# Two-layer modulated trunk: feed-forward, attention with causal convolution, feed-forward

A Trainium2 kernel in Tile, and a series of changes to it. Each change is traced through the code, then its result is given.

The kernel keeps the activations as eight fp32 tiles `x` and runs, for each of two layers, `ffn`, `mixer` and `ffn` again. The sync queue loads weights, ScalarE and VectorE split each fp32 block into a high and a low F32R half, and TensorE adds three products per block into six `acc` banks; most first feed-forward products go through seven combined block products. `Tail.add` multiplies each result by a gate column of `fin` and adds it to `x`. The modulation values are sums of `w_ada` rows against `cb`: the first ones are made just before and in `side_by_side`, and later ones wait in the list `jobs`, which `next_job` pops between matmul groups. Data dependencies between tile accesses and the release of tagged slots order the engines, and the position of each Python call decides which write a read follows.

## The inputs

The reference program's inputs, by name, type and shape:

~~~text
x: float32 [1, 512, 1024]
c: float32 [1, 1024]
w_ada: float32 [2, 1024, 9216]
b_ada: float32 [2, 9216]
norm_g: float32 [2, 3, 1024]
w_in: float32 [2, 1024, 3072]
q_norm_g: float32 [2, 64]
k_norm_g: float32 [2, 64]
conv_w: float32 [2, 3, 512]
conv_b: float32 [2, 512]
w_out: float32 [2, 1024, 1024]
ffn_w1: float32 [2, 2, 1024, 5632]
ffn_w2: float32 [2, 2, 2816, 1024]
~~~

## The kernel

This version passes the check below.

~~~python
import math
from contextlib import ExitStack, nullcontext
import numpy as np
import concourse.bass as bass
import concourse.tile as tile
from concourse import mybir
from concourse._compat import with_exitstack
F32 = mybir.dt.float32
F32R = mybir.dt.float32r
BF16 = mybir.dt.bfloat16
I32 = mybir.dt.int32
AF = mybir.ActivationFunctionType
ALU = mybir.AluOpType
AX = mybir.AxisListType
D = 1024
S = 512
DEPTH = 2
KD = D // 128
HEADS = 8
HD = 64
DFF = 2816
NF = DFF // 128
EPS = 1e-6
NEG = -1e30
NP = NF // 2
PARTS = ((0, 4), (4, 4), (8, 3))
MIXER = (("heads", 0), ("heads", 1), ("conv", 0), ("heads", 2), ("heads", 3), ("conv", 1), ("conv", 2), ("conv", 3))
SUMMED = 1536
ROOTED = 2560
DRAINED = 3328
PACE = 768
LATER = 2048
EARLY = 128
AHEAD = 2
LOADED = 2
SUMS = 2
MOVING = {2: 0, 1: 1, 3: 2, 5: 3, 7: 4, 6: 5, 4: 6, 11: 1, 12: 0, 13: 1, 14: 0, 21: 6, 22: 2, 23: 6, 24: 2}
SPLIT = 3
HALVES = (slice(0, 256), slice(256, 512))
def _units(t):
    for l in range(DEPTH):
        for s in range(3):
            if s == 1:
                for kind, n in MIXER:
                    if kind == "heads":
                        for u in range(4):
                            yield ("qkv", l, n, u), t["w_qkv"][l, n, u], 768
                    else:
                        for c in (2, 1, 0):
                            yield ("gcu", l, n, c), t["w_gcu"][l, n, c], D
                for j in range(KD):
                    yield ("out", l, j), t["w_out"][l, j], D
                continue
            which = s // 2
            for group in _ffn_order():
                for u in group:
                    if u[0] == "part":
                        p = u[1]
                        for j in range(KD):
                            src = t["w2a"][l, which, p, j] if p < 2 else t["w2b"][l, which, j]
                            yield ("w2", l, which, p, j), src, 2 * PARTS[p][1] * 128
                    elif u[1] < 20:
                        yield ("w1", l, which, *u), t["w1"][l, which, u[0]], D
def _ffn_order():
    order = [[(0, 11), (0, 12)], [(0, 13), (0, 14)], [(0, 21), (0, 22)], [(0, 23), (0, 24)], [(1, 1), (1, 2)]]
    ends = [p0 + n - 1 for p0, n in PARTS]
    for n in range(1, NP - 2):
        order += [[(n, 5)], [(n, 6)]]
        if n - 1 in ends:
            order += [[("part", ends.index(n - 1))]]
        order += [[u] for u in ((n + 1, 1), (n, 7), (n + 1, 2), (n, 4), (n, 3))]
    n, m = NP - 2, NP - 1
    order += [[u] for u in ((n, 5), (n, 6), (m, 1), (n, 7), (m, 2), (m, 5), (m, 6), (n, 4), (m, 7), (n, 3), (m, 4),
                            (m, 3))]
    return order + [[("part", len(PARTS) - 1)]]
@with_exitstack
def trunk(ctx: ExitStack, tc: tile.TileContext, t: dict):
    nc = tc.nc
    PSUM = bass.MemoryType.PSUM
    base = ctx.enter_context(tc.tile_pool(name="base", bufs=1))
    wp = ctx.enter_context(tc.tile_pool(name="wp", bufs=1))
    tmp = ctx.enter_context(tc.tile_pool(name="tmp", bufs=1))
    psum = ctx.enter_context(tc.tile_pool(name="psum", bufs=1, space=PSUM))
    def acc_bank():
        return psum.tile([128, 512], F32, name="acc", tag="acc", bufs=6)
    def tp_bank(dt=F32):
        return psum.tile([128, 512], dt, name="tp", tag="tp", bufs=2)
    s_bank = acc_bank
    def half_kb(name):
        return tmp.tile([128, S], F32, name=name, tag="ev", bufs=8)
    def sums():
        return tmp.tile([128, S], F32, name="ssq", tag="ssq", bufs=1)
    cb = base.tile([128, D], F32, name="cb")
    x = [base.tile([128, S], F32, name=f"x{j}") for j in range(KD)]
    par = base.tile([128, t["par"].shape[1]], F32, name="par")
    b_ada = par[:, 0:144].rearrange("p (l s m j) -> p l s m j", l=DEPTH, s=3, m=3)
    norm_g = par[:, 144:192].rearrange("p (l s j) -> p l s j", l=DEPTH, s=3)
    conv_w = par[:, 192:216].rearrange("p (l j k) -> p l j k", l=DEPTH, j=4)
    conv_b = par[:, 216:224].rearrange("p (l j) -> p l j", l=DEPTH)
    ident = base.tile([128, 128], F32, name="ident")
    mask = base.tile([128, 512], F32, name="mask")
    identr = base.tile([128, 128], F32R, name="identr")
    ones = base.tile([128, 1], F32, name="ones")
    nc.vector.memset(ones, 1.0)
    row = base.tile([1, 128], F32, name="row")
    nc.vector.memset(row, 1.0)
    qkg = base.tile([128, DEPTH, 4, HD], F32, name="qkg")
    def late_constants():
        nc.sync.dma_start(mask, t["mask"])
        nc.sync.dma_start(qkg.rearrange("p l q h -> p (l q h)"), t["qkg"].to_broadcast([128, DEPTH * 4 * HD]))
        nc.vector.tensor_copy(identr, ident)
        for l in range(DEPTH):
            nc.vector.tensor_scalar(qkg[:, l, 0:2], qkg[:, l, 0:2], HD ** -0.5, None, op0=ALU.mult)
    def raw_tile():
        return wp.tile([128, 1024], F32, name="raw", tag="raw", bufs=5)
    def load(src, n=1024):
        raw = raw_tile()[:, :n]
        nc.sync.dma_start(raw, src)
        return raw
    def halves(key, raw, n=1024):
        pool, bufs = place.get(key, (wp, 4))
        hi = pool.tile([128, 1024], F32R, name="whi", tag="whi", bufs=bufs)[:, :n]
        lo = pool.tile([128, 1024], F32R, name="wlo", tag="wlo", bufs=bufs)[:, :n]
        nc.scalar.activation(hi, raw, AF.Copy)
        nc.vector.tensor_tensor(out=lo, in0=raw, in1=hi.bitcast(F32), op=ALU.subtract)
        return hi, lo
    order = list(_units(t))
    loaded, fetched = {}, []
    blocks = {}
    sum_pool = []
    def add_block(out, src):
        nc.gpsimd.dma_start(out, src, accum_op=ALU.add)
    def load_unit(key, src, n):
        if key[0] != "w1":
            return load(src, n)
        b11, b12, b21, b22 = (src[b] for b in range(4))
        pair, which = key[:4], key[4]
        if which > 10:
            return load(src[which - 11])
        b = blocks.setdefault(pair, {})
        if which == 1:
            b[11] = sum_pool[0].tile([128, 1024], F32, name="left", tag="left", bufs=3)
            nc.sync.dma_start(b[11], b11)
            return b[11]
        if which == 5:
            b["sum"] = sum_pool[0].tile([128, 1024], F32, name="sum", tag="sum", bufs=2)
            nc.sync.dma_start(b["sum"], b21)
            add_block(b["sum"], b22)
            return b["sum"]
        if which == 2:
            b[12] = load(b12)
            return b[12]
        return load(b22) if which == 4 else None
    def split_unit(key, raw, src, n):
        if key[0] != "w1" or key[4] > 10:
            return halves(key, raw, n)
        pair, which = key[:4], key[4]
        b = blocks[pair]
        if which == 6:
            raw = b.pop("sum")
        elif which == 7:
            raw = b.pop(11)
        elif which == 3:
            raw = blocks.pop(pair)[12]
        out = halves(key, raw)
        if which == 1:
            nc.scalar.activation(raw, raw, AF.Copy, scale=-1.0)
        elif which == 5:
            nc.vector.tensor_tensor(out=raw, in0=raw, in1=b[11], op=ALU.add)
            add_block(b[11], src[2])
        elif which == 6:
            nc.vector.tensor_tensor(out=b[12], in0=b[12], in1=raw, op=ALU.subtract)
        return out
    place = {}
    lead = [AHEAD, LOADED, SUMS]
    hold = [len(order)]
    def fetch(upto):
        for i in range(min(upto + lead[1] + lead[2], len(order))):
            key, src, n = order[i]
            if i not in loaded and (i < upto + lead[1] or key[0] == "w1" and key[4] == 5):
                loaded[i] = load_unit(key, src, n)
        for i in range(len(fetched), min(upto, hold[0])):
            key, src, n = order[i]
            fetched.append(split_unit(key, loaded[i], src, n))
            loaded[i] = None
    used = [0]
    def weights(*key):
        i = used[0]
        used[0] += 1
        assert order[i][0] == key, (order[i][0], key)
        fetch(i + 1 + lead[0])
        return fetched[i]
    steps = []
    def after(columns, step):
        steps.append([columns, step])
    def tick(columns):
        if steps:
            steps[0][0] -= columns
            while steps and steps[0][0] <= 0:
                over, step = steps.pop(0)
                step()
                if steps:
                    steps[0][0] += over
    def flush():
        while steps:
            steps.pop(0)[1]()
    def bulk(out, a, b, first, last):
        product(out, a, b, first, last)
        tick(out.shape[-1])
    def product(out, a, b, first, last):
        nc.tensor.matmul(out, a[0], b[0], start=first, stop=False)
        nc.tensor.matmul(out, a[0], b[1], start=False, stop=False)
        nc.tensor.matmul(out, a[1], b[0], start=False, stop=last)
    def shared_bulk(out, a, b, first):
        for i, (p, q) in enumerate(((a[0], b[0]), (a[0], b[1]), (a[1], b[0]))):
            nc.tensor.matmul(out, p, q, start=first and i == 0, stop=i == 2, skip_group_check=True)
        tick(out.shape[-1])
    mods = {}
    def mod_tile(l, s):
        raw = base.tile([128, 3, KD], F32, name=f"mod{l}{s}")
        fin = base.tile([128, 3, KD], F32, name=f"fin{l}{s}")
        mods[l, s] = raw, fin
        return raw, fin
    def ada_load(l, s, m, j):
        w = wp.tile([128, D], F32, name="ada", tag="ada", bufs=2)
        nc.sync.dma_start(w, t["w_ada"][l, (s * 3 + m) * KD + j])
        return w
    def ada_job(w, l, s, m, j):
        raw, _ = mods[l, s]
        nc.vector.scalar_tensor_tensor(w, w, 1.0, cb, op0=ALU.mult, op1=ALU.mult,
                                       accum_out=raw[:, m, j:j + 1])
    def ada_norm(l, s, j):
        raw, fin = mods[l, s]
        nc.vector.tensor_tensor(out=fin[:, 0:2, j], in0=raw[:, 0:2, j], in1=b_ada[:, l, s, 0:2, j], op=ALU.add)
        nc.vector.scalar_tensor_tensor(fin[:, 1, j], fin[:, 1, j], 1.0, norm_g[:, l, s, j],
                                       op0=ALU.add, op1=ALU.mult)
    def ada_gate(l, s):
        raw, fin = mods[l, s]
        nc.vector.tensor_tensor(out=fin[:, 2], in0=raw[:, 2], in1=b_ada[:, l, s, 2], op=ALU.add)
        if s != 1:
            nc.vector.tensor_scalar(fin[:, 2], fin[:, 2], 0.5, None, op0=ALU.mult)
    jobs = []
    ended = []
    ready = []
    def next_job(n=1):
        for _ in range(n):
            if jobs:
                fetch_job(2)
                f, args = jobs.pop(0)
                w = ready.pop(0)
                with tc.issue_after(ended[0].ins) if ended else nullcontext():
                    f(*w, *args)
    def fetch_job(n):
        for f, args in jobs[len(ready):n]:
            ready.append([ada_load(*args)] if f is ada_job else [])
    def later(l, s):
        def gate(l, s):
            for j in range(KD):
                jobs.append((ada_job, (l, s, 2, j)))
            jobs.append((ada_gate, (l, s)))
        def norm(l, s):
            mod_tile(l, s)
            for j in range(KD):
                for m in range(2):
                    jobs.append((ada_job, (l, s, m, j)))
            jobs.append((ada_norm, (l, s, slice(0, KD))))
        if s == 0:
            gate(l, 0 if l == 0 else 1)
            if l == 0:
                norm(l, 1)
                gate(l, 1)
            norm(l, 2)
            if l > 0:
                gate(l, 2)
        elif l + 1 < DEPTH:
            gate(l, 2)
            norm(l + 1, 0)
            gate(l + 1, 0)
            norm(l + 1, 1)
    def rsqrt(ss, n, inv):
        def small(dt=F32):
            return tmp.tile([128, 8], dt, name="sm", tag="sm", bufs=24)[:, :n]
        def product(p, q):
            o = small()
            nc.vector.tensor_tensor(out=o, in0=p, in1=q, op=ALU.mult)
            return o
        def line(p, k, c, dt=F32):
            o = small(dt)
            nc.vector.tensor_scalar(o, p, k, c, op0=ALU.mult, op1=ALU.add)
            return o
        def joined(p, c, q, op):
            o = small()
            nc.vector.scalar_tensor_tensor(o, p, c, q, op0=op, op1=ALU.mult)
            return o
        a = line(ss, inv, EPS)
        y = line(a.bitcast(I32), -0.5, float(0x5F1FFFF9), I32).bitcast(F32)
        k = 0.703952253
        y = joined(joined(product(y, y), -k, a, ALU.mult), k * 2.38924456, y, ALU.add)
        e = product(product(y, y), a)
        return joined(product(line(e, 0.375, -1.25), e), 1.875, y, ALU.add)
    def squares(acc, j, cols):
        if j == 0:
            nc.scalar.activation(acc[:, cols], x[j][:, cols], AF.Square)
            return
        sq = half_kb("sq")[:, :cols.stop - cols.start]
        nc.scalar.activation(sq, x[j][:, cols], AF.Square)
        nc.vector.tensor_tensor(out=acc[:, cols], in0=acc[:, cols], in1=sq, op=ALU.add)
    def inv_rms(acc, n):
        ss = tp_bank()
        for i in range(n):
            nc.tensor.matmul(ss[:, i:i + 1], acc[:, i * 128:(i + 1) * 128], ones, start=(i == 0), stop=(i == n - 1),
                             skip_group_check=True)
        return rsqrt(ss[:, 0:n], n, 1.0 / D)
    def spread(r, rb=None):
        n = r.shape[-1]
        rb = tp_bank() if rb is None else rb
        for i in range(n):
            nc.tensor.transpose(rb[:, i * 128:(i + 1) * 128], r[:, i:i + 1].to_broadcast([128, 128]), ident)
        return rb[:, :n * 128]
    def new_h():
        two = [base.tile([128, 14 * S], F32R, name="h", tag="h", bufs=2) for _ in range(2)]
        return [two[k // 2][:, k % 2 * 7 * S:(k % 2 + 1) * 7 * S] for k in range(KD // 2)] + two
    def plain(h):
        hh = [h[k // 2][:, k % 2 * 1024:k % 2 * 1024 + 512] for k in range(KD)]
        hl = [h[k // 2][:, k % 2 * 1024 + 512:k % 2 * 1024 + 1024] for k in range(KD)]
        return hh, hl
    def moving(h, k, which):
        o = MOVING[which] * 512
        return h[k][:, o:o + 256], h[k][:, o + 256:o + 512]
    def scaled(z, l, s, rb, cols, j):
        nc.vector.scalar_tensor_tensor(z, x[j][:, cols], mods[l, s][1][:, 1, j:j + 1], rb, op0=ALU.mult, op1=ALU.mult)
    def shifted(hi, lo, l, s, z, j):
        shift = mods[l, s][1][:, 0, j:j + 1]
        nc.scalar.activation(hi, z, AF.Identity, bias=shift)
        nc.vector.scalar_tensor_tensor(lo, z, shift, hi.bitcast(F32), op0=ALU.add, op1=ALU.subtract)
    def modulate(h, l, s, rb, cols, j):
        hh, hl = plain(h)
        z = half_kb("z")[:, :cols.stop - cols.start]
        scaled(z, l, s, rb, cols, j)
        shifted(hh[j][:, cols], hl[j][:, cols], l, s, z, j)
    class Blocks:
        def __init__(self, l, s, h, pool, first):
            self.l, self.s, self.h, self.pool = l, s, h, pool
            self.first = [v.rearrange("p (k i n) -> p k i n", k=2, i=2) for v in first]
            self.late = {}
            self.made = set()
        def shift(self, out, z, j):
            nc.scalar.activation(out, z, AF.Identity, bias=mods[self.l, self.s][1][:, 0, j:j + 1])
        def early(self, rb, k):
            z = half_kb("z").rearrange("p (i n) -> p i n", i=2)
            v = self.first[k // 2][:, k % 2]
            for i, j in enumerate((2 * k + 1, 2 * k)):
                scaled(z[:, i], self.l, self.s, rb, HALVES[0], j)
                self.shift(v[:, i], z[:, i], j)
            to = self.h[k][:, 0:1024].rearrange("p (c i n) -> p c i n", c=2, i=2)
            split(to[:, :, 0], to[:, :, 1], v)
        def put(self, two, which, v):
            o = MOVING[which] * 512
            to = self.h[KD // 2 + two].rearrange("p (k c) -> p k c", k=2)[:, :, o:o + 512]
            split(to[:, :, 0:256], to[:, :, 256:512], v)
        def combine(self, out, a, b):
            nc.vector.tensor_tensor(out=out, in0=a, in1=b, op=ALU.subtract)
        def second(self, rb, two):
            b12, b22 = [self.pool.tile([128, S], F32, name="tv", tag="tv", bufs=4)
                        .rearrange("p (k n) -> p k n", k=2) for _ in range(2)]
            for i, v in enumerate((b12, b22)):
                for k in range(2):
                    j = 4 * two + 2 * k + i
                    scaled(v[:, k], self.l, self.s, rb, HALVES[1], j)
                    self.shift(v[:, k], v[:, k], j)
                self.put(two, 21 + i, v)
            self.late[two] = b12, b22, half_kb("t").rearrange("p (k n) -> p k n", k=2)
            self.made.update((p, two) for p in (21, 22, 23, 24, 3))
        def t1(self, two):
            b12, b22, t = self.late[two]
            self.combine(t, b12, self.first[two][:, :, 1])
            self.put(two, 5, t)
            self.made.add((5, two))
        def t2(self, two):
            b12, b22, t = self.late[two]
            self.combine(t, b22, t)
            self.put(two, 6, t)
            self.made.add((6, two))
        def t3(self, two):
            b12, b22, t = self.late[two]
            self.combine(b12, b12, b22)
            self.put(two, 7, b12)
            self.made.add((7, two))
        def t4(self, two):
            b12, b22, t = self.late[two]
            self.combine(t, self.first[two][:, :, 0], t)
            self.put(two, 4, t)
            self.made.add((4, two))
    def split(hi, lo, v):
        nc.scalar.activation(hi, v, AF.Copy)
        return nc.vector.tensor_tensor(out=lo, in0=v, in1=hi.bitcast(F32), op=ALU.subtract)
    class Tail:
        blocks = []
        def __init__(self, l, s):
            self.l, self.s = l, s
            self.nl, self.ns = (l, s + 1) if s < 2 else (l + 1, 0)
            self.last = self.nl == DEPTH
            if not self.last:
                self.acc = sums()
        def add(self, j, ps, cols, done):
            gate = mods[self.l, self.s][1][:, 2, j:j + 1]
            nc.vector.scalar_tensor_tensor(x[j][:, cols], ps, gate, x[j][:, cols], op0=ALU.mult, op1=ALU.add)
            if done and self.last:
                nc.sync.dma_start(t["out"][j][:, cols], x[j][:, cols])
            elif done:
                squares(self.acc, j, cols)
        def run(self, ks, key, done, pool=None, side_by_side=0, late=None, then=None):
            ws = {}
            n = len(ks) + (late is not None)
            def products(ps, j, cols, which):
                for i in which:
                    a = [w[:, i * 128:(i + 1) * 128] for w in ws[j]]
                    bulk(ps, a, [v[:, cols] for v in ks[i]], i == 0, i == n - 1)
            def part(j, cols):
                ps = acc_bank()[:, :cols.stop - cols.start]
                products(ps, j, cols, range(n))
                self.add(j, ps, cols, done)
            full = KD - SPLIT if done else KD
            j0 = 0
            if side_by_side:
                banks = [acc_bank() for _ in range(2)]
                for j in range(2):
                    ws[j] = weights(*key, j)
                    products(banks[j], j, slice(0, S), range(n - side_by_side))
                if late:
                    ks.append(late())
                for j in range(2):
                    products(banks[j], j, slice(0, S), range(n - side_by_side, n))
                    self.add(j, banks[j], slice(0, S), done)
                if then:
                    then()
                j0 = 2
            for j in range(j0, full):
                if not done:
                    next_job()
                ws[j] = weights(*key, j)
                part(j, slice(0, S))
                if not done and j < KD - 1:
                    next_job()
            if full == KD:
                return None
            for j in range(full, KD):
                ws[j] = weights(*key, j)
            fetch(used[0] + (4 if key[0] == "out" else 4 - SPLIT))
            h = blocks = None
            if not self.last:
                h = new_h()
                blocks = Blocks(self.nl, self.ns, h, *pool()) if self.ns != 1 else None
            def norm(cols):
                r = []
                after(SUMMED, lambda: r.append(inv_rms(self.acc[:, cols], 2)))
                after(SUMMED if blocks and cols.start else ROOTED, lambda: r.append(spread(r[0])))
                return r
            def change(half, r):
                for j in range(KD):
                    after(EARLY, lambda j=j: modulate(h, self.nl, self.ns, r[1], HALVES[half], j))
            r = None
            for cols in HALVES:
                for j in range(full, KD):
                    part(j, cols)
                if self.last:
                    continue
                flush()
                r = norm(cols)
                if cols.start:
                    continue
                if blocks:
                    for k in range(KD // 2):
                        after(EARLY, lambda k=k, r=r: blocks.early(r[1], k))
                else:
                    change(0, r)
            if blocks:
                self.blocks[:] = [blocks]
                for two in range(2):
                    after(EARLY, lambda two=two: blocks.second(r[1], two))
                for step in (blocks.t1, blocks.t2, blocks.t3):
                    for two in range(2):
                        after(LATER, lambda step=step, two=two: step(two))
            elif not self.last:
                change(1, r)
            return h
    def evacuation(l, which, hid_pool):
        banks, sums_of = {}, {}
        hid = {}
        waiting = []
        def opened():
            while waiting:
                in_halves(*waiting.pop(0))
        def silu(v):
            nc.scalar.activation(v, v, AF.Silu)
        def added(n, i, bank):
            v = sums_of[n, i]
            nc.vector.tensor_tensor(out=v, in0=bank, in1=v, op=ALU.add)
            return v
        def copied(n, i):
            sums_of[n, i] = half_kb("ev")
            nc.scalar.activation(sums_of[n, i], banks[n, "a"], AF.Copy)
        def hidden(n, half, gate, up):
            v = half_kb("hid")
            nc.vector.tensor_tensor(out=v, in0=up, in1=gate, op=ALU.mult)
            if hid_pool:
                in_halves(n, half, v)
            else:
                waiting.append((n, half, v))
        def in_halves(n, half, v):
            if n not in hid:
                hp = hid_pool[0]
                hid[n] = [hp.tile([128, 2, S], F32R, name=m, tag=m, bufs=PARTS[0][1]) for m in ("hidh", "hidl")]
            a, b = [z[:, :, HALVES[half]] for z in hid[n]]
            ended[:] = [split(a, b, v.rearrange("p (f n) -> p f n", f=2))]
        def done(n, p):
            if p == 1:
                copied(n, 1)
            elif p == 2:
                silu(added(n, 1, banks.pop((n, "b"))))
            elif p == 6:
                copied(n, 2)
            elif p == 7:
                copied(n, 3)
                added(n, 3, banks[n, "c"])
            elif p == 4:
                hidden(n, 0, sums_of.pop((n, 1)), banks.pop((n, "a")))
            elif p == 3:
                gate = added(n, 2, banks.pop((n, "c")))
                silu(gate)
                hidden(n, 1, gate, sums_of.pop((n, 3)))
                sums_of.pop((n, 2))
            elif p in (12, 22):
                sums_of[n, p] = half_kb("ev")
                nc.scalar.activation(sums_of[n, p], banks.pop((n, BANKS[p])), AF.Silu)
            elif p in (14, 24):
                hidden(n, p // 20, sums_of.pop((n, p - 2)), banks.pop((n, BANKS[p])))
        return banks, done, hid, opened
    BANKS = {1: "a", 6: "a", 7: "a", 4: "a", 2: "b", 5: "c", 3: "c",
             11: 11, 12: 11, 13: 21, 14: 21, 21: 12, 22: 12, 23: 22, 24: 22}
    kept = {}
    class Feed:
        def __init__(self, l, which, h, group, banks):
            self.h, self.group, self.banks = h, group, banks
            self.opened = set()
            self.ws = []
            for n, p in group:
                if p == 11:
                    hold[0] = used[0] + 4
                self.ws.append(kept.pop(p) if p > 20 else weights("w1", l, which, n, p))
                if 10 < p < 20:
                    kept[p + 10] = self.ws[-1]
                if p in (1, 2, 5, 11, 13, 21, 23):
                    banks[n, BANKS[p]] = acc_bank()
                    self.opened.add((n, p))
        def step(self, k):
            for (n, p), w in zip(self.group, self.ws):
                while (2 < p < 10 or p > 20) and (p, k // 2) not in Tail.blocks[0].made:
                    steps.pop(0)[1]()
                for f in range(2):
                    o = (f * 4 + k) * 128
                    shared_bulk(self.banks[n, BANKS[p]][:, f * 256:f * 256 + 256], [v[:, o:o + 128] for v in w],
                                moving(self.h, k, p), (n, p) in self.opened and k == f == 0)
    def feed(l, which, h, group, banks, done):
        f = Feed(l, which, h, group, banks)
        for k in range(KD // 2):
            f.step(k)
        for n, p in group:
            done(n, p)
        if group[-1][1] > 20:
            release(group[-1][1] == 24)
    def release(last):
        if last:
            hold[0] = len(order)
            for two in range(2):
                after(LATER, lambda two=two: Tail.blocks[0].t4(two))
        else:
            hold[0] += 2
        fetch(used[0] + (AHEAD if last else 2))
    def ffn(l, s, h, carried, groups=()):
        which = s // 2
        tail = Tail(l, s)
        later(l, s)
        pool = []
        banks, done, hid, opened = evacuation(l, which, pool)
        todo = _ffn_order()
        if groups:
            todo = todo[groups[1]:]
            groups[0](banks, done)
        while todo[0][0] != (1, 4):
            feed(l, which, h, todo.pop(0), banks, done)
        flush()
        carried.close()
        stack = ExitStack()
        pool.append(stack.enter_context(tc.tile_pool(name="hid", bufs=1)))
        opened()
        for at, group in enumerate(todo):
            if group[0][0] != "part":
                feed(l, which, h, group, banks, done)
                if group[0][1] in (7, 3):
                    left = len(jobs) - (2 * KD - 1) * sum(g[0][0] == "part" and g[0][1] < len(PARTS) - 1 for g in todo[at:])
                    places = sum(g[0][1] in (7, 3) for g in todo[at:])
                    next_job(max(0, -(-left // places)))
                continue
            p = group[0][1]
            p0, np = PARTS[p]
            ks = [[z[:, f] for z in hid[n]] for n in range(p0, p0 + np) for f in range(2)]
            def room():
                hp = pool[0]
                return (stack.enter_context(tc.tile_pool(name="next", bufs=1)),
                        [hp.tile([128, D], F32, name="hva", tag=m, bufs=PARTS[0][1]) for m in ("hidh", "hidl")])
            out = tail.run(ks, ("w2", l, which, p), p == len(PARTS) - 1, room, 2 if p == len(PARTS) - 1 else 0)
        assert not jobs, len(jobs)
        return out, stack
    def mixer(l, s, h):
        hh, hl = plain(h)
        spare = [z[:, 4 * S:] for z in h[:KD // 2]]
        turns = {"v": 0, "abb": 0}
        def spare_part(name, n):
            i = turns[name]
            turns[name] = (i + 1) % (12 if name == "v" else 6)
            per = 3 * S // n
            return spare[i // per + (0 if name == "v" else 2)][:, i % per * n:i % per * n + n]
        tail = Tail(l, s)
        mix = ExitStack()
        mp = mix.enter_context(tc.tile_pool(name="mix", bufs=1))
        finished = set()
        y = {}
        def project(g):
            ws = [weights("qkv", l, g, u) for u in range(4)]
            qk, v = [], []
            for pair in ((0, 1), (2, 3)):
                if g == 0 and pair[0]:
                    flush()
                banks = [acc_bank()[:, :384] for _ in pair]
                for k in range(KD):
                    o = (k % 2) * 384
                    for b, ps in zip(pair, banks):
                        tb = slice(b * 128, (b + 1) * 128)
                        bulk(ps, (hh[k][:, tb], hl[k][:, tb]), [w[:, o:o + 384] for w in ws[k // 2]],
                             k == 0, k == KD - 1)
                ss = tmp.tile([128, 8], F32, name="sm", tag="sm", bufs=24)
                raw = []
                for i, ps in enumerate(banks):
                    sq = mp.tile([128, 256], F32, name="qq", tag="qq", bufs=2)
                    nc.scalar.activation(sq, ps[:, 0:256], AF.Square)
                    nc.vector.reduce_sum(ss[:, 4 * i:4 * i + 4], sq.rearrange("p (a h) -> p a h", h=HD), axis=AX.X)
                    vt = spare_part("v", 256).rearrange("p (i m h) -> p i m h", i=2, m=2)
                    split(vt[:, :, 0], vt[:, :, 1], ps[:, 256:384].rearrange("p (i h) -> p i h", h=HD))
                    v.append(vt)
                    qn = mp.tile([128, 256], F32, name="qn", tag="qn", bufs=3).rearrange("p (a h) -> p a h", h=HD)
                    nc.vector.tensor_tensor(out=qn, in0=ps[:, 0:256].rearrange("p (a h) -> p a h", h=HD),
                                            in1=qkg[:, l], op=ALU.mult)
                    raw.append(qn)
                r = rsqrt(ss, 8, 1.0 / HD)
                for i, qn in enumerate(raw):
                    nc.vector.tensor_tensor(out=qn, in0=qn, op=ALU.mult,
                                            in1=r[:, 4 * i:4 * i + 4, None].to_broadcast([128, 4, HD]))
                    qt = mp.tile([128, 6, 2, HD], F32R, name="qk", tag="qk", bufs=4)
                    split(qt[:, 0:2, 0], qt[:, 0:2, 1], qn[:, 0:2])
                    split(qt[:, 2:4], qt[:, 4:6], qn[:, 2:4, None, :].to_broadcast([128, 2, 2, HD]))
                    qk.append(qt)
            return qk, v
        def attend(g, qk, v):
            y[g] = mp.tile([128, S], F32, name="ya", tag="y", bufs=8)
            stacks = [[None] * 3 for _ in range(2)]
            probs, moved = {}, {}
            def lift(i, n):
                stacks[i][n] = stack(qk, i + 2 * n)
            def soften(b, i):
                probs[b, i] = softmax(b, stacks[i])
            def turn(b, i):
                half = b // 2
                if b % 2 == 0:
                    moved[half, i] = [mp.tile([128, 4, 256], F32R, name=n, tag=n, bufs=2) for n in ("ph", "pl")]
                    for z in moved[half, i]:
                        nc.gpsimd.memset(z[:, 2 * half + 1, 0:128].bitcast(F32), 0.0)
                p = probs.pop((b, i))
                pt = tp_bank()
                for c in range(b + 1):
                    nc.tensor.transpose(pt[:, c * 128:(c + 1) * 128], p[:, c * 128:(c + 1) * 128], ident)
                hi, lo = [z[:, 0:b + 1, (b % 2) * 128:(b % 2 + 1) * 128] for z in moved[half, i]]
                split(hi, lo, pt[:, :(b + 1) * 128].rearrange("p (c n) -> p c n", n=128))
            def weigh(half, i):
                ps = s_bank()[:, :256]
                n = 2 * half + 2
                for c in range(n):
                    for m, z in enumerate(moved[half, i]):
                        nc.tensor.matmul(ps, v[c][:, i], z[:, c], start=c == m == 0, stop=c == n - 1 and m == 1)
                rows, others = slice(64 * i, 64 * i + 64), slice(64 - 64 * i, 128 - 64 * i)
                out = y[g][rows, HALVES[half]]
                nc.scalar.activation(out, ps[others], AF.Copy)
                nc.vector.tensor_tensor(out=out, in0=ps[rows], in1=out, op=ALU.add)
            todo = [(lift, i, n) for n in range(3) for i in range(2)]
            todo += [(soften, b, i) for b in range(2) for i in range(2)]
            todo += [(turn, 0, 0), (turn, 0, 1), (soften, 2, 0), (turn, 1, 0), (soften, 2, 1), (turn, 1, 1),
                     (soften, 3, 0), (weigh, 0, 0), (soften, 3, 1), (weigh, 0, 1)]
            todo += [(turn, b, i) for b in (2, 3) for i in range(2)]
            todo += [(weigh, 1, i) for i in range(2)]
            for n, (f, *args) in enumerate(todo):
                after(PACE if n else DRAINED, lambda f=f, args=args: f(*args))
            after(0, lambda: finished.add(g))
        def stack(qk, c):
            ps = tp_bank(F32R)
            for b in range(4):
                nc.tensor.transpose(ps[:, b * 128:(b + 1) * 128], qk[b][:, c], identr)
            st = spare_part("abb", S)
            nc.scalar.activation(st, ps.bitcast(F32), AF.Copy)
            return st
        def softmax(b, stacks):
            a, b1, b2 = stacks
            w = (b + 1) * 128
            n = max(w, 256)
            ps = s_bank()
            nc.tensor.matmul(ps[:, :n], a[:, b * 128:w], b1[:, :n], start=True, stop=False)
            nc.tensor.matmul(ps[:, :n], a[:, b * 128:w], b2[:, :n], start=False, stop=True)
            p = half_kb("p")[:, :w]
            m = tmp.tile([128, 8], F32, name="sm", tag="sm", bufs=24)
            nc.vector.tensor_tensor_reduce(out=p, in0=ps[:, :w], in1=mask[:, 512 - w:], scale=-1.0,
                                           scalar=3.0e38, op0=ALU.add, op1=ALU.min, accum_out=m[:, 0:1])
            nc.scalar.activation(p, p, AF.Exp, bias=m[:, 0:1], scale=-1.0, accum_out=m[:, 1:2])
            nc.vector.reciprocal(m[:, 2:3], m[:, 1:2])
            nc.vector.tensor_scalar(p, p, m[:, 2:3], None, op0=ALU.mult)
            return p
        def conv(j):
            ps = [None] * 3
            for c in (2, 1, 0):
                w = weights("gcu", l, j, c)
                p = acc_bank()
                for k in range(KD):
                    bulk(p, [v[:, k * 128:(k + 1) * 128] for v in w], (hh[k], hl[k]), k == 0, k == KD - 1)
                ps[c] = p
            gb, gc, u = ps
            cu = mp.tile([128, S + 2], F32, name="cu", tag="cu", bufs=1)
            nc.gpsimd.memset(cu[:, 0:2], 0.0)
            nc.scalar.activation(cu[:, 2:], u, AF.Copy)
            nc.vector.tensor_tensor(out=cu[:, 2:], in0=gc, in1=cu[:, 2:], op=ALU.mult)
            yt = mp.tile([128, S], F32, name="yc", tag="y", bufs=8)
            cw = conv_w[:, l, j]
            nc.scalar.activation(yt, cu[:, 2:], AF.Identity, bias=conv_b[:, l, j:j + 1], scale=cw[:, 2:3])
            nc.vector.scalar_tensor_tensor(yt, cu[:, 1:S + 1], cw[:, 1:2], yt, op0=ALU.mult, op1=ALU.add)
            nc.vector.scalar_tensor_tensor(yt, cu[:, 0:S], cw[:, 0:1], yt, op0=ALU.mult, op1=ALU.add)
            nc.vector.tensor_tensor(out=yt, in0=gb, in1=yt, op=ALU.mult)
            y[4 + j] = yt
        for kind, n in MIXER:
            if kind == "heads":
                attend(n, *project(n))
            else:
                conv(n)
        while finished < {0, 1, 2}:
            steps.pop(0)[1]()
        ks = []
        yh, yl = hh, hl
        yh[0], yl[0] = [tmp.tile([128, S], F32R, name="y0", tag="ev", bufs=8) for _ in range(2)]
        def halved(i, k):
            split(yh[i], yl[i], y[k])
            return yh[i], yl[i]
        for i, k in enumerate((4, 5, 6, 7, 0, 1, 2)):
            ks.append(halved(i, k))
        stack = ExitStack()
        op = []
        def last_heads():
            flush()
            return halved(KD - 1, 3)
        def room():
            mix.close()
            open_sums()
            op.append(stack.enter_context(tc.tile_pool(name="out", bufs=1)))
            for j in range(KD - SPLIT, KD):
                place["out", l, j] = op[0], SPLIT
        return tail.run(ks, ("out", l), True, lambda: (op[0], first_tiles(op[0])), 1, last_heads, room), stack
    def first_tiles(pool):
        return [pool.tile([128, D], F32, name="hva", tag="hva", bufs=2) for _ in range(2)]
    def open_sums():
        sum_stack.append(ExitStack())
        sum_pool[:] = [sum_stack[0].enter_context(tc.tile_pool(name="sum", bufs=1))]
    sum_stack = []
    mod_tile(0, 0)
    open_sums()
    stack = ExitStack()
    sp = stack.enter_context(tc.tile_pool(name="start", bufs=1))
    ada = []
    def load_ada():
        ada.append(sp.tile([128, 2, D], F32, name="ada", tag="ada", bufs=3))
        nc.sync.dma_start(ada[-1], t["w_ada"][0, 0:2 * KD].rearrange("(m j) p n -> j p m n", m=2)[len(ada) - 1])
    c = [half_kb("c")[0:1] for _ in range(2)]
    for half in range(2):
        nc.sync.dma_start(c[half], t["c"][:, half * 512:half * 512 + 512])
    load_ada()
    for j in range(KD):
        nc.sync.dma_start(x[j], t["xT"][j])
        if j == 3:
            nc.sync.dma_start(ident, t["ident"])
            nc.sync.dma_start(par, t["par"])
    load_ada()
    lead[:] = 0, 0, 0
    fetch(4)
    for half in range(2):
        ps = acc_bank()
        cols = slice(half * 512, half * 512 + 512)
        nc.tensor.matmul(ps, row, c[half], start=True, stop=True)
        nc.scalar.activation(cb[:, cols], ps, AF.Silu)
    for m in range(2):
        ada_job(ada[0][:, m], 0, 0, m, 0)
    acc = sums()
    for j in range(KD):
        squares(acc, j, slice(0, S))
    load_ada()
    load_ada()
    rb = spread(inv_rms(acc, 4), acc_bank())
    h = new_h()
    first = Blocks(0, 0, h, sp, first_tiles(sp))
    Tail.blocks[:] = [first]
    def side_by_side(banks, done):
        plain_groups = _ffn_order()[:4]
        feeds = [Feed(0, 0, h, sum(plain_groups[i:i + 2], []), banks) for i in (0, 2)]
        for k in range(KD // 2):
            for j in (2 * k, 2 * k + 1):
                for m in range(2) if j else ():
                    ada_job(ada[j][:, m], 0, 0, m, j)
                if j and len(ada) < KD:
                    load_ada()
            ada_norm(0, 0, slice(2 * k, 2 * k + 2))
            first.early(rb[:, 0:256], k)
            feeds[0].step(k)
            if k % 2:
                first.second(rb[:, 256:512], k // 2)
                feeds[1].step(k - 1)
                feeds[1].step(k)
        lead[:] = AHEAD, LOADED, SUMS
        for step in (first.t1, first.t2, first.t3):
            for two in range(2):
                after(LATER, lambda step=step, two=two: step(two))
        for group in plain_groups:
            for n, p in group:
                done(n, p)
        release(True)
        late_constants()
    groups = (side_by_side, 4)
    for l in range(DEPTH):
        for s in range(3):
            if s == 1:
                stack.close()
                sum_stack.pop().close()
                h, stack = mixer(l, s, h)
            else:
                h, stack = ffn(l, s, h, stack, groups)
                groups = ()
    stack.close()
    sum_stack.pop().close()
def _mask():
    p = np.arange(128)[:, None]
    s = np.arange(512)[None, :]
    dist = 384 + p - s
    n = np.zeros((128, 512), np.int64)
    for window, dilation in ((128, 1), (512, 4), (2048, 16)):
        n += (dist >= 0) & (dist <= window) & (dist % dilation == 0)
    return np.where(n > 0, np.log(np.maximum(n, 1)), NEG).astype(np.float32)
def _laid_out(inp):
    c = np.ascontiguousarray
    a = {k: np.asarray(v) for k, v in inp.items()}
    out = {}
    out["c"] = c(a["c"].reshape(1, D))
    out["xT"] = c(a["x"][0].T.reshape(KD, 128, S))
    out["w_ada"] = c(a["w_ada"].transpose(0, 2, 1).reshape(DEPTH, 72, 128, D))
    out["par"] = c(np.concatenate([
        a["b_ada"].reshape(DEPTH * 72, 128).T,
        a["norm_g"].reshape(DEPTH * 3 * KD, 128).T,
        a["conv_w"].reshape(DEPTH, 3, 4, 128).transpose(3, 0, 2, 1).reshape(128, 24),
        a["conv_b"].reshape(DEPTH * 4, 128).T], axis=1))
    out["ident"] = np.eye(128, dtype=np.float32)
    out["mask"] = _mask()
    q, k = a["q_norm_g"], a["k_norm_g"]
    out["qkg"] = c(np.stack([q, q, k, k], axis=1).reshape(1, DEPTH * 4 * HD))
    w = a["w_in"]
    qkv = w[:, :, :1536].reshape(DEPTH, 4, 2, 128, 3, 4, 128)
    out["w_qkv"] = c(qkv.transpose(0, 5, 1, 3, 2, 4, 6).reshape(DEPTH, 4, 4, 128, 768))
    gcu = w[:, :, 1536:].reshape(DEPTH, KD, 128, 3, 4, 128)
    out["w_gcu"] = c(gcu.transpose(0, 4, 3, 2, 1, 5).reshape(DEPTH, 4, 3, 128, D))
    wo = a["w_out"].reshape(DEPTH, KD, 128, KD, 128)
    wo = np.concatenate([wo[:, 4:], wo[:, :4]], axis=1)
    out["w_out"] = c(wo.transpose(0, 3, 2, 1, 4).reshape(DEPTH, KD, 128, D))
    w1 = a["ffn_w1"].reshape(DEPTH, 2, KD // 2, 2, 128, 2, NP, 2, 128)
    out["w1"] = c(w1.transpose(0, 1, 6, 5, 3, 4, 7, 2, 8).reshape(DEPTH, 2, NP, 4, 128, D))
    w2 = a["ffn_w2"].reshape(DEPTH, 2, NF, 128, KD, 128)
    wa = w2[:, :, :16].reshape(DEPTH, 2, 2, 8, 128, KD, 128)
    out["w2a"] = c(wa.transpose(0, 1, 2, 5, 4, 3, 6).reshape(DEPTH, 2, 2, KD, 128, D))
    out["w2b"] = c(w2[:, :, 16:].transpose(0, 1, 4, 3, 2, 5).reshape(DEPTH, 2, KD, 128, 768))
    return out
def kernel(**inputs):
    import concourse.bacc as bacc
    from concourse.bass_utils import run_bass_kernel_spmd as run
    nc = bacc.Bacc("TRN2", target_bir_lowering=False, num_devices=1, dynamic_dma_scratch_size=1024)
    arrays, aps = {}, {}
    for name, a in _laid_out(inputs).items():
        arrays[f"in_{name}"] = a
        aps[name] = nc.dram_tensor(f"in_{name}", a.shape, F32, kind="ExternalInput").ap()
    aps["out"] = nc.dram_tensor("out_0", (KD, 128, S), F32, kind="ExternalOutput").ap()
    with tile.TileContext(nc) as tc:
        trunk(tc, aps)
    r = run(nc, [arrays], core_ids=[0])
    out = r.results[0]["out_0"]
    return np.ascontiguousarray(out.reshape(D, S).T)[None]
~~~

## The check

Each version is built for the chip and then run in the instruction-level simulator with its race detector on. The run must end, and the outputs must be finite and agree with the reference within bounds. A version can fail by a data race (a PSUM bank conflict among them), a semaphore race, a deadlock, NaN or inf, wrong values, a read of memory that it has not written, or a refusal by the build. The simulator fills memory that was never written with NaN and refuses most reads of bytes that still belong to an earlier tile. Tile gives a tile its slot at its first write; tiles of one tag take their slots in the order in which the code first writes them, while other ready work may be reordered; a deadlock over slots is found when the kernel is built.

## Change 1, to the kernel above

~~~diff
--- before.py
+++ after.py
@@ -594,13 +594,16 @@
         stack = ExitStack()
         pool.append(stack.enter_context(tc.tile_pool(name="hid", bufs=1)))
         opened()
+        share = 0
         for at, group in enumerate(todo):
             if group[0][0] != "part":
                 feed(l, which, h, group, banks, done)
-                if group[0][1] in (7, 3):
-                    left = len(jobs) - (2 * KD - 1) * sum(g[0][0] == "part" and g[0][1] < len(PARTS) - 1 for g in todo[at:])
-                    places = sum(g[0][1] in (7, 3) for g in todo[at:])
-                    next_job(max(0, -(-left // places)))
+                left = len(jobs) - (2 * KD - 1) * sum(g[0][0] == "part" and g[0][1] < len(PARTS) - 1 for g in todo[at:])
+                places = sum(g[0][0] != "part" for g in todo[at:])
+                share += max(0, left) / places
+                if share >= 1 or places == 1:
+                    next_job(round(share))
+                    share = 0
                 continue
             p = group[0][1]
             p0, np = PARTS[p]
~~~

The change spreads the queued `jobs` over every feed group after `opened()`, with an accumulating `share`, instead of over the groups with product 7 or 3 alone. Two things are to be checked: whether `ada_gate` for `mods[l, s]` has been popped before `Tail.add` of the first part reads that gate, and whether `jobs` is empty when `assert not jobs` is reached.

`later(0, 0)` queues eight `ada_job` entries and then `ada_gate` for `mods[0, 0]`, followed by 17, 9 and 17 more: 52 jobs, the gate ninth. After `opened()`, `todo` starts at `(1, 4)` with 63 feed groups, 18 of them ahead of part 0. Two parts reserve 15 jobs each, so `left` is 22. `share` grows by 22/63, 22/62 and 22/61 to 1.06, and `next_job(round(share))` runs one job. The three-group cycle repeats down to `places` 46, so six jobs have run when part 0 begins.

In `Tail.run` the `next_job()` ahead of `part(j, slice(0, S))` runs the seventh, an `ada_job`. For `j = 0`, `Tail.add` then reads `gate = mods[self.l, self.s][1][:, 2, j:j + 1]`. Row 2 of that `fin` is written by `ada_gate`, which stands second in the remaining queue, so the read meets bytes never written.

`assert not jobs` comes later and would hold: at `places == 1` the rounded `share` is at least `left`, which drains the queue.

Verdict: it reads memory that it has not written, or goes out of bounds.

Result: the version read memory that it had not written, or went out of bounds.

~~~text
RuntimeError: Attempt to read data for sbuf tensor fin00_86 (id: 23) accessed memory that's uninitialized
~~~

## Change 2, to the kernel above

~~~diff
--- before.py
+++ after.py
@@ -815,12 +815,13 @@
         plain_groups = _ffn_order()[:4]
         feeds = [Feed(0, 0, h, sum(plain_groups[i:i + 2], []), banks) for i in (0, 2)]
         for k in range(KD // 2):
-            for j in (2 * k, 2 * k + 1):
-                for m in range(2) if j else ():
-                    ada_job(ada[j][:, m], 0, 0, m, j)
-                if j and len(ada) < KD:
-                    load_ada()
-            ada_norm(0, 0, slice(2 * k, 2 * k + 2))
+            if k > 1:
+                for j in (2 * k, 2 * k + 1):
+                    for m in range(2):
+                        ada_job(ada[j - KD // 2][:, m], 0, 0, m, j)
+                    if len(ada) < KD // 2:
+                        load_ada()
+                ada_norm(0, 0, slice(2 * k, 2 * k + 2))
             first.early(rb[:, 0:256], k)
             feeds[0].step(k)
             if k % 2:
~~~

The change makes `side_by_side` run `ada_job`, `load_ada` and `ada_norm` only for `k > 1`, reading `ada[j - KD // 2]` and stopping the loads at `KD // 2` tiles. Two things are to be checked: whether `ada[j - KD // 2]` holds the weights of column `j` when `ada_job` reads it, and whether `fin` for columns 0 to 3 is written before `first.early` and `first.second` read it.

`load_ada` appends a tile and loads the column `[len(ada) - 1]`. Four calls stand ahead of the loop, so `ada[0]` to `ada[3]` hold columns 0 to 3, and `if len(ada) < KD // 2` admits no further load. At `k = 2`, `ada_job(ada[j - KD // 2][:, m], 0, 0, m, j)` with `j = 4` reads `ada[0]`: column 0's weights, already multiplied in place by the earlier `ada_job(ada[0][:, m], 0, 0, m, 0)`. Columns 4 to 7 would receive wrong sums, but that fault begins in the third pass of the loop.

Rows 0 and 1 of `fin` are written by `ada_norm`, whose calls in the loop now cover `slice(4, 6)` at `k = 2` and `slice(6, 8)` at `k = 3`. At `k = 0`, `first.early(rb[:, 0:256], k)` takes `j = 1` first, and `scaled` uses `mods[l, s][1][:, 1, j:j + 1]` as its multiplier. Column 1 of `fin` has received no write at that point, so the first pass already reads uninitialised bytes.

Verdict: it reads memory that it has not written, or goes out of bounds.

Result: the version read memory that it had not written, or went out of bounds.

~~~text
RuntimeError: Attempt to read data for sbuf tensor fin00_86 (id: 23) accessed memory that's uninitialized
~~~

## Change 3, to the kernel above

~~~diff
--- before.py
+++ after.py
@@ -781,27 +781,33 @@
     sp = stack.enter_context(tc.tile_pool(name="start", bufs=1))
     ada = []
     def load_ada():
-        ada.append(sp.tile([128, 2, D], F32, name="ada", tag="ada", bufs=3))
-        nc.sync.dma_start(ada[-1], t["w_ada"][0, 0:2 * KD].rearrange("(m j) p n -> j p m n", m=2)[len(ada) - 1])
+        j = KD // 2 + len(ada)
+        ada.append(sp.tile([128, 2, D], F32, name="ada", tag="ada", bufs=2))
+        nc.sync.dma_start(ada[-1], t["w_ada"][0, 0:2 * KD].rearrange("(m j) p n -> j p m n", m=2)[j])
+    ccol = sp.tile([128, KD], F32, name="ccol")
+    nc.sync.dma_start(ccol, t["ccol"])
     c = [half_kb("c")[0:1] for _ in range(2)]
     for half in range(2):
         nc.sync.dma_start(c[half], t["c"][:, half * 512:half * 512 + 512])
-    load_ada()
     for j in range(KD):
         nc.sync.dma_start(x[j], t["xT"][j])
         if j == 3:
             nc.sync.dma_start(ident, t["ident"])
             nc.sync.dma_start(par, t["par"])
-    load_ada()
+    rows = {}
+    for m in (1, 0):
+        rows[m] = []
+        for k in range(KD // 2):
+            pool, name = ((sp, "adar"), (wp, "ada"))[k % 2]
+            rows[m].append(pool.tile([128, 1024], F32, name=name, tag=name, bufs=2).rearrange("p (i n) -> p i n", i=2))
+            nc.sync.dma_start(rows[m][-1], t["w_mod"][m, k])
+    nc.scalar.activation(ccol, ccol, AF.Silu)
     lead[:] = 0, 0, 0
-    fetch(4)
     for half in range(2):
         ps = acc_bank()
         cols = slice(half * 512, half * 512 + 512)
         nc.tensor.matmul(ps, row, c[half], start=True, stop=True)
         nc.scalar.activation(cb[:, cols], ps, AF.Silu)
-    for m in range(2):
-        ada_job(ada[0][:, m], 0, 0, m, 0)
     acc = sums()
     for j in range(KD):
         squares(acc, j, slice(0, S))
@@ -815,12 +821,13 @@
         plain_groups = _ffn_order()[:4]
         feeds = [Feed(0, 0, h, sum(plain_groups[i:i + 2], []), banks) for i in (0, 2)]
         for k in range(KD // 2):
-            for j in (2 * k, 2 * k + 1):
-                for m in range(2) if j else ():
-                    ada_job(ada[j][:, m], 0, 0, m, j)
-                if j and len(ada) < KD:
-                    load_ada()
-            ada_norm(0, 0, slice(2 * k, 2 * k + 2))
+            if k > 1:
+                for j in (2 * k, 2 * k + 1):
+                    for m in range(2):
+                        ada_job(ada[j - KD // 2][:, m], 0, 0, m, j)
+                    if len(ada) < KD // 2:
+                        load_ada()
+                ada_norm(0, 0, slice(2 * k, 2 * k + 2))
             first.early(rb[:, 0:256], k)
             feeds[0].step(k)
             if k % 2:
@@ -863,6 +870,9 @@
     out["c"] = c(a["c"].reshape(1, D))
     out["xT"] = c(a["x"][0].T.reshape(KD, 128, S))
     out["w_ada"] = c(a["w_ada"].transpose(0, 2, 1).reshape(DEPTH, 72, 128, D))
+    wm = a["w_ada"][0, :, :2 * D].reshape(KD // 2, 2, 128, 2, D)[..., :S]
+    out["w_mod"] = c(wm.transpose(3, 0, 2, 1, 4))
+    out["ccol"] = c(a["c"].reshape(KD, 128).T)
     out["par"] = c(np.concatenate([
         a["b_ada"].reshape(DEPTH * 72, 128).T,
         a["norm_g"].reshape(DEPTH * 3 * KD, 128).T,
~~~

The change loads `rows` from a new `w_mod`, applies Silu to a new `ccol`, drops the early `fetch(4)`, and restricts `load_ada`, `ada_job` and `ada_norm` to the upper four columns. Two things are to be checked: whether `mods[0, 0]` holds columns 0 to 3 before `first.early` reads them, and whether the two-slot tags `adar` and `ada` give every `rows` tile a slot.

The modulation values that `first.early` reads come from `fin`, and `ada_norm` writes them out of `raw`. Nothing added uses `rows` or `ccol` beyond loading them and applying Silu to `ccol` in place. The diff drops the two `ada_job` calls for column 0, and under `if k > 1:` the loop calls `ada_norm` for `slice(4, 6)` and `slice(6, 8)` only. At `k = 0`, `first.early(rb[:, 0:256], k)` starts with `j = 1`, and `scaled` passes `mods[l, s][1][:, 1, j:j + 1]` to `scalar_tensor_tensor`. No write to `fin` precedes that read, so it takes memory that was never filled.

The eight `rows` tiles share slots as follows: for each `m`, `k` = 0 and 2 use `adar`, and `k` = 1 and 3 use `ada` of `wp`. That is four tiles per two-slot tag. Each tile's one access is its own `dma_start`, so the slots of `m = 1` come free when those loads finish, and the loads of `m = 0` take them. The slots hold; the missing columns of `fin` decide.

Verdict: it reads memory that it has not written, or goes out of bounds.

Result: the version read memory that it had not written, or went out of bounds.

~~~text
RuntimeError: Attempt to read data for sbuf tensor fin00_86 (id: 23) accessed memory that's uninitialized
~~~

## Change 4, to the kernel above

~~~diff
--- before.py
+++ after.py
@@ -781,33 +781,54 @@
     sp = stack.enter_context(tc.tile_pool(name="start", bufs=1))
     ada = []
     def load_ada():
-        ada.append(sp.tile([128, 2, D], F32, name="ada", tag="ada", bufs=3))
-        nc.sync.dma_start(ada[-1], t["w_ada"][0, 0:2 * KD].rearrange("(m j) p n -> j p m n", m=2)[len(ada) - 1])
+        j = KD // 2 + len(ada)
+        ada.append(sp.tile([128, 2, D], F32, name="ada", tag="ada", bufs=2))
+        nc.sync.dma_start(ada[-1], t["w_ada"][0, 0:2 * KD].rearrange("(m j) p n -> j p m n", m=2)[j])
+    ccol = sp.tile([128, KD], F32, name="ccol")
+    nc.sync.dma_start(ccol, t["ccol"])
     c = [half_kb("c")[0:1] for _ in range(2)]
     for half in range(2):
         nc.sync.dma_start(c[half], t["c"][:, half * 512:half * 512 + 512])
-    load_ada()
     for j in range(KD):
         nc.sync.dma_start(x[j], t["xT"][j])
         if j == 3:
             nc.sync.dma_start(ident, t["ident"])
             nc.sync.dma_start(par, t["par"])
-    load_ada()
+    rows = {}
+    for m in (1, 0):
+        rows[m] = []
+        for k in range(KD // 2):
+            pool, name = ((sp, "adar"), (wp, "ada"))[k % 2]
+            rows[m].append(pool.tile([128, 1024], F32, name=name, tag=name, bufs=2).rearrange("p (i n) -> p i n", i=2))
+            nc.sync.dma_start(rows[m][-1], t["w_mod"][m, k])
+    nc.scalar.activation(ccol, ccol, AF.Silu)
     lead[:] = 0, 0, 0
-    fetch(4)
     for half in range(2):
         ps = acc_bank()
         cols = slice(half * 512, half * 512 + 512)
         nc.tensor.matmul(ps, row, c[half], start=True, stop=True)
         nc.scalar.activation(cb[:, cols], ps, AF.Silu)
-    for m in range(2):
-        ada_job(ada[0][:, m], 0, 0, m, 0)
     acc = sums()
     for j in range(KD):
         squares(acc, j, slice(0, S))
+    rb = spread(inv_rms(acc, 4), acc_bank())
+    flat = {}
+    for m in (1, 0):
+        ps = acc_bank()[0:1]
+        for k in range(KD):
+            nc.tensor.matmul(ps, ccol[:, k:k + 1], rows[m][k // 2][:, k % 2], start=k == 0, stop=k == KD - 1)
+        flat[m] = half_kb("row")[0:1]
+        nc.scalar.activation(flat[m], ps, AF.Copy)
+    fetch(4)
     load_ada()
     load_ada()
-    rb = spread(inv_rms(acc, 4), acc_bank())
+    ps = tp_bank()
+    for m in (1, 0):
+        for j in range(KD // 2):
+            nc.tensor.matmul(ps[:, m * 4 + j:m * 4 + j + 1], flat[m][:, j * 128:j * 128 + 128], row[:, 0:1],
+                             start=m == 1 and j == 0, stop=True, skip_group_check=True)
+    nc.scalar.activation(mods[0, 0][0][:, 0:2, 0:KD // 2], ps[:, 0:8].rearrange("p (m j) -> p m j", m=2), AF.Copy)
+    ada_norm(0, 0, slice(0, KD // 2))
     h = new_h()
     first = Blocks(0, 0, h, sp, first_tiles(sp))
     Tail.blocks[:] = [first]
@@ -815,12 +836,13 @@
         plain_groups = _ffn_order()[:4]
         feeds = [Feed(0, 0, h, sum(plain_groups[i:i + 2], []), banks) for i in (0, 2)]
         for k in range(KD // 2):
-            for j in (2 * k, 2 * k + 1):
-                for m in range(2) if j else ():
-                    ada_job(ada[j][:, m], 0, 0, m, j)
-                if j and len(ada) < KD:
-                    load_ada()
-            ada_norm(0, 0, slice(2 * k, 2 * k + 2))
+            if k > 1:
+                for j in (2 * k, 2 * k + 1):
+                    for m in range(2):
+                        ada_job(ada[j - KD // 2][:, m], 0, 0, m, j)
+                    if len(ada) < KD // 2:
+                        load_ada()
+                ada_norm(0, 0, slice(2 * k, 2 * k + 2))
             first.early(rb[:, 0:256], k)
             feeds[0].step(k)
             if k % 2:
@@ -863,6 +885,9 @@
     out["c"] = c(a["c"].reshape(1, D))
     out["xT"] = c(a["x"][0].T.reshape(KD, 128, S))
     out["w_ada"] = c(a["w_ada"].transpose(0, 2, 1).reshape(DEPTH, 72, 128, D))
+    wm = a["w_ada"][0, :, :2 * D].reshape(KD // 2, 2, 128, 2, D)[..., :S]
+    out["w_mod"] = c(wm.transpose(3, 0, 2, 1, 4))
+    out["ccol"] = c(a["c"].reshape(KD, 128).T)
     out["par"] = c(np.concatenate([
         a["b_ada"].reshape(DEPTH * 72, 128).T,
         a["norm_g"].reshape(DEPTH * 3 * KD, 128).T,
~~~

The change computes the first four shift and scale columns of `mods[0, 0]` by matmuls of `ccol` with `rows`, leaving the other four to `ada_job` with two `ada` slots. Two things are to be checked: whether the eight one-column matmuls into `ps` keep each other's results under one `start`, and whether the `rows` loads get `adar` and `ada` slots without waiting on work that needs them.

The first matmul into `ps` has `m == 1` and `j == 0`, writes column 4 on all 128 partitions and carries the only `start`. The Trainium skill's page "PSUM — Partial Sum Buffer" says such a matmul clears the written-bits of its whole bank over the quadrants it writes, and that a later one without the flag overwrites where the bit is clear. The other seven write columns 5 to 7 and 0 to 3, once each, in a bank that `tp_bank()` gives to this tile alone. All eight values survive. The copy fills `raw` columns 0 to 3, and `ada_norm(0, 0, slice(0, KD // 2))` writes `fin` ahead of `first.early`; columns 4 to 7 follow at `k` = 2 and 3.

Each `m` takes two `adar` and two `ada` slots, so the `m = 0` loads wait for the `m = 1` matmuls. Those need `ccol` and `rows[1]`; the work ahead of them needs `c`, `x`, `ident`. Every one of these loads is requested before `rows[0]`, so no wait closes a circle.

Verdict: it passes the check.

Result: the version passed the check.

## Change 5, to the kernel above

~~~diff
--- before.py
+++ after.py
@@ -594,13 +594,19 @@
         stack = ExitStack()
         pool.append(stack.enter_context(tc.tile_pool(name="hid", bufs=1)))
         opened()
+        share = 0
+        jobs_after_gate = len(jobs) - KD - 1
         for at, group in enumerate(todo):
             if group[0][0] != "part":
                 feed(l, which, h, group, banks, done)
-                if group[0][1] in (7, 3):
-                    left = len(jobs) - (2 * KD - 1) * sum(g[0][0] == "part" and g[0][1] < len(PARTS) - 1 for g in todo[at:])
-                    places = sum(g[0][1] in (7, 3) for g in todo[at:])
-                    next_job(max(0, -(-left // places)))
+                left = len(jobs) - (2 * KD - 1) * sum(g[0][0] == "part" and g[0][1] < len(PARTS) - 1 for g in todo[at:])
+                places = sum(g[0][0] != "part" for g in todo[at:])
+                share += max(0, left) / places
+                if l == 0 and len(jobs) > jobs_after_gate:
+                    share = 1
+                if share >= 1 or places == 1:
+                    next_job(round(share))
+                    share = 0
                 continue
             p = group[0][1]
             p0, np = PARTS[p]
~~~

The change spreads `jobs` over all feed groups by an accumulating `share`, and in layer 0 runs one per group while `len(jobs)` exceeds `jobs_after_gate`. Two things are to be checked: whether `ada_gate` for `mods[l, s]` runs before the first part's `Tail.add` in every `ffn` call, and whether the rounding of `share` still leaves `jobs` empty at `assert not jobs`.

In layer 0 each `ffn` call queues 52 jobs, with `ada_gate` for its own `mods[l, s]` ninth, and `jobs_after_gate` is 52 - 8 - 1 = 43. While `len(jobs)` exceeds 43, `share` is set to 1 and each feed group runs one job. Groups one to nine after `opened()` therefore pop the eight `ada_job` entries and the gate, and part 0 stands behind group 18. In layer 1, `gate(1, 0)` was queued by `later(0, 2)` and `gate(1, 2)` by `later(1, 0)`; both belong to an earlier `ffn` call, which ends with its queue empty. Every first `Tail.add` reads a written gate.

At the last feed group, `(10, 3)`, `places` is 1 and no reserved part remains, so `left` equals `len(jobs)`. `share` is then a carried fraction of at least 0 plus `left`, and `round(share)` is no smaller than `left`. `next_job` pops until the list is empty, its `if jobs:` absorbing any excess. With no jobs queued, as in `ffn(1, 2, ...)`, the call is `next_job(0)`. The assertion holds.

Verdict: it passes the check.

Result: the version passed the check.

## Change 6, to the kernel above

~~~diff
--- before.py
+++ after.py
@@ -800,8 +800,6 @@
         cols = slice(half * 512, half * 512 + 512)
         nc.tensor.matmul(ps, row, c[half], start=True, stop=True)
         nc.scalar.activation(cb[:, cols], ps, AF.Silu)
-    for m in range(2):
-        ada_job(ada[0][:, m], 0, 0, m, 0)
     acc = sums()
     for j in range(KD):
         squares(acc, j, slice(0, S))
~~~

The change removes the two `ada_job` calls on `ada[0]` that stand between the computation of `cb` and the squares. Two things are to be checked: whether column 0 of `raw` in `mods[0, 0]` is written by some other call before `ada_norm` reads it, and whether the slot of `ada[0]` is released so that the fourth `load_ada` can take it.

`ada_norm(0, 0, slice(2 * k, 2 * k + 2))` reads `raw[:, 0:2, j]`, which at `k = 0` means columns 0 and 1 of shift and scale. In `side_by_side`, the columns come from `for m in range(2) if j else ():`. At `j = 0` that loop iterates over the empty tuple; at `j = 1` it calls `ada_job` twice and fills column 1. Column 0 was the work of the two removed calls, each storing its sum through `accum_out=raw[:, m, j:j + 1]`. The first `ada_norm` therefore adds `b_ada` to a range of `raw` of which column 1 is written and column 0 is not. This happens ahead of `first.early`, so the half-written tile is met there first.

For the slots, `ada` has `bufs=3` and four `load_ada` calls precede the loop. The only remaining access to `ada[0]` is its own load, so that slot is released once the load is done, and the fourth load takes it without waiting on any `ada_job`. Slot order stays intact; the unwritten column 0 decides.

Verdict: it reads memory that it has not written, or goes out of bounds.

Result: the version read memory that it had not written, or went out of bounds.

~~~text
RuntimeError: Attempt to read data for sbuf tensor mod00_85 (id: 22) accessed memory that's partially uninitialized
~~~

## Change 7, to the kernel above

~~~diff
--- before.py
+++ after.py
@@ -786,7 +786,6 @@
     c = [half_kb("c")[0:1] for _ in range(2)]
     for half in range(2):
         nc.sync.dma_start(c[half], t["c"][:, half * 512:half * 512 + 512])
-    load_ada()
     for j in range(KD):
         nc.sync.dma_start(x[j], t["xT"][j])
         if j == 3:
~~~

The change removes the first `load_ada()` call, which stood before the loads of `x`, so one fewer `ada` tile is loaded ahead of `side_by_side`. Two things are to be checked: whether every `ada[j]` has been appended and loaded with its own column's weights before `ada_job` indexes it, and whether the three `ada` slots are released in an order that lets the remaining loads proceed.

`load_ada` loads the column `[len(ada) - 1]` after its append, so tile `ada[j]` always carries column `j`, whichever call creates it. The call behind the loads of `x` now makes `ada[0]`, ahead of `ada_job(ada[0][:, m], 0, 0, m, 0)`. The two calls behind `squares` make `ada[1]` and `ada[2]`. In `side_by_side` nothing runs for `j = 0`. At `j = 1` the list holds three tiles, and after its jobs the loop appends `ada[3]`; in general iteration `j` appends `ada[j + 2]`, up to `ada[7]` at `j = 5`. Each tile from `ada[3]` on is thus requested two iterations ahead of its use, and no index runs past the list.

With three slots, `ada[3]` reuses that of `ada[0]`, whose two jobs stand ahead of the loop. After that, `ada[j + 2]` reuses the slot of `ada[j - 1]`, whose jobs were issued in the preceding iteration. Those jobs read only `cb` and their own tile, and the VectorE work issued between them reads `fin` columns already written, so every load finds a slot that finished work releases.

Verdict: it passes the check.

Result: the version passed the check.

## Change 8, on top of change 4

~~~diff
--- before.py
+++ after.py
@@ -789,6 +789,7 @@
     c = [half_kb("c")[0:1] for _ in range(2)]
     for half in range(2):
         nc.sync.dma_start(c[half], t["c"][:, half * 512:half * 512 + 512])
+    load_ada()
     for j in range(KD):
         nc.sync.dma_start(x[j], t["xT"][j])
         if j == 3:
~~~

The change adds a `load_ada()` call before the loads of `x`, so three `ada` tiles are requested before `side_by_side` where two were before. Two things are to be checked: whether the third tile's load can wait for a slot of the two-slot `ada` tag without holding up the `ada_job` that frees `ada[0]`, and whether each `ada[j - KD // 2]` still holds column `j`.

The three calls ahead of `side_by_side` make `ada[0]`, `ada[1]` and `ada[2]`; the tag has `bufs=2`, so the third load waits for the jobs on `ada[0]` at `k = 2`. Those jobs read `ada[0]` and `cb`. The vector work ahead of them in the loop, `first.early` for `k` = 0 and 1 and `first.second` for half 0, uses `rb`, `x` and `fin` columns 0 to 3. The feeds use the four `w1` units of `fetch(4)`. All of these loads are requested ahead of `ada[2]`, and `weights` with a zero `lead` asks for nothing past index 3. The wait on `ada[0]` therefore ends.

`j = KD // 2 + len(ada)` is taken ahead of the append, so `ada[i]` holds column 4 + `i`. At `j = 4` the list has three tiles, and `load_ada()` adds `ada[3]` with column 7. Its load waits for `ada[1]`, freed by the jobs at `j = 5`, which do not read `ada[3]`. The list then has four tiles, loading stops, and `ada[j - KD // 2]` matches column `j` for 4 to 7.

Verdict: it passes the check.

Result: the version passed the check.
